# A change to a kernel

A Trainium2 kernel in Tile. Each change is traced through the code before it is run; then its result is given, and at the end why.

## The inputs

From the reference program:

~~~python
D_MODEL = 2048
BATCH = 1
SEQ = 256
DEPTH = 2
D_ATTN = D_MODEL
D_SSM = D_MODEL
D_MIX = D_ATTN + D_SSM
HEAD_DIM = 128
N_HEADS_ATTN = D_ATTN // HEAD_DIM
N_KV_GROUPS = 2
HEADS_PER_GROUP = N_HEADS_ATTN // N_KV_GROUPS
KV_WIDTH = N_KV_GROUPS * HEAD_DIM
CMP_BLOCK = 32
CMP_STRIDE = 16
CMP_RATIO = CMP_BLOCK // CMP_STRIDE
CMP_HIDDEN = 256
SLC_BLOCK = 64
N_SELECT = 16
WINDOW = 512
Q_BLOCK = 128
ROPE_THETA = 10000.0
NEG_INF = -1e30
SEL_FORCED = 1e4
SSM_HEAD_DIM = 64
N_HEADS_SSM = D_SSM // SSM_HEAD_DIM
N_SSM_GROUPS = 8
SSM_HEADS_PER_GROUP = N_HEADS_SSM // N_SSM_GROUPS
D_STATE = 128
CONV_WIDTH = 4
CONV_DIM = D_SSM + 2 * N_SSM_GROUPS * D_STATE
SSD_CHUNK = 256
PROJ_WIDTHS = (D_ATTN, KV_WIDTH, KV_WIDTH, KV_WIDTH, KV_WIDTH, KV_WIDTH, KV_WIDTH,
               3 * N_HEADS_ATTN, D_ATTN, CONV_DIM, N_HEADS_SSM, D_SSM)
D_PROJ = sum(PROJ_WIDTHS)
POS_OFFSET_MAX = 4096
kernel_name = "hymba_nsa_mamba2_hybrid"
_first_inputs = setup_inputs
~~~

The reference program's inputs, by name, type and shape:

~~~text
x: float32 [1, 256, 2048]
positions: int32 [1, 256]
norm_w: float32 [2, 2048]
w_in: float32 [2, 2048, 11856]
cmp_pe_k: float32 [2, 32, 128]
cmp_w1_k: float32 [2, 32, 128, 256]
cmp_w2_k: float32 [2, 256, 128]
cmp_pe_v: float32 [2, 32, 128]
cmp_w1_v: float32 [2, 32, 128, 256]
cmp_w2_v: float32 [2, 256, 128]
conv_w: float32 [2, 4, 4096]
conv_b: float32 [2, 4096]
dt_bias: float32 [2, 32]
a_log: float32 [2, 32]
d_skip: float32 [2, 32]
norm_attn_w: float32 [2, 2048]
norm_ssm_w: float32 [2, 2048]
w_out: float32 [2, 4096, 2048]
final_norm_w: float32 [2048]
~~~

## The kernel

This version passes the check below.

~~~python
from contextlib import ExitStack
import numpy as np
import concourse.bacc as bacc
import concourse.bass as bass
import concourse.tile as tile
from concourse import mybir
from concourse._compat import with_exitstack
from concourse.bass_utils import run_bass_kernel_spmd
F32 = mybir.dt.float32
F32R = mybir.dt.float32r
I32 = mybir.dt.int32
AF = mybir.ActivationFunctionType
OP = mybir.AluOpType
SEQ, DM, DEPTH = 256, 2048, 2
NK = DM // 128
EPS = 1e-6
NEG = -1e30
O_Q, O_KC, O_VC, O_KS, O_VS, O_KW, O_VW = 0, 2048, 2304, 2560, 2816, 3072, 3328
O_GATE, O_ZA, O_X, O_B, O_C, O_DT, O_ZS = 3584, 3632, 5680, 7728, 8752, 9776, 9808
P_NW, P_CW, P_CB, P_DS, P_NA, P_NS = 0, 16, 144, 176, 192, 208
P_PE, P_DTB, P_AL, P_FN, NP_ = 224, 288, 320, 352, 368
C_ID, C_MK, C_M2, C_CM, C_RV, C_E, C_I4, C_IF, C_SG, NC_ = 0, 128, 512, 768, 800, 801, 833, 865, 866, 867
def coltiles():
    t = [("gd", 0)]
    for g in range(8):
        t += [("C", g), ("B", g), ("x", 2 * g), ("x", 2 * g + 1), ("z", 2 * g), ("z", 2 * g + 1)]
    t += [("kc", 0), ("kc", 1), ("vc", 0), ("vc", 1)]
    t += [("ks", 0), ("kw", 0), ("ks", 1), ("kw", 1), ("q", 0), ("q", 1)]
    t += [("vs", 0), ("vw", 0), ("vs", 1), ("vw", 1)]
    for p in range(8):
        if p < 7:
            t += [("q", 2 * p + 2), ("q", 2 * p + 3)]
        t += [("za", 2 * p), ("za", 2 * p + 1)]
    return t
COL0 = {"C": O_C, "B": O_B, "x": O_X, "z": O_ZS, "kc": O_KC, "vc": O_VC, "ks": O_KS,
        "kw": O_KW, "vs": O_VS, "vw": O_VW, "q": O_Q, "za": O_ZA}
def items():
    out = []
    n = 0
    s = None
    for kind, i in coltiles():
        for hf in range(2):
            out.append(("p", kind, i, hf))
            if kind == "kc" and s is None:
                s = 0
            if s is not None:
                s += 1
                while n < 32 and s > 7 and n < (s - 7) * 32 // 13:
                    out.append(("w", n // 16, n % 16))
                    n += 1
    tail = out[-4:]
    del out[-4:]
    for half in range(2):
        for d in range(NK):
            out += [("o", d, 2 - 2 * half, half), ("o", d, 3 - 2 * half, half)]
            if half == 0 and d == 1:
                out += tail
    return out
ITEMS = items()
WITEMS = [it for it in ITEMS if it[0] != "w"]
NS = len(WITEMS)
NW1 = 32
@with_exitstack
def body(ctx: ExitStack, tc: tile.TileContext, wst, w1, xin, pos, w2, par, con, y):
    nc = tc.nc
    ACT, DVE, PE, POOL = nc.scalar, nc.vector, nc.tensor, nc.gpsimd
    NR, NH, NL, LH, LL = 5, 4, 4, 2, 2
    pp = ctx.enter_context(tc.tile_pool(name="pp", bufs=1))
    qq = ctx.enter_context(tc.tile_pool(name="qq", bufs=1, space=bass.MemoryType.PSUM))
    ctx.enter_context(tc.manual_schedule())
    cnt = [0]
    def sb(shape, tag, dt=F32, bufs=1):
        cnt[0] += 1
        return pp.tile(shape, dt, tag=tag, name=f"{tag}_{cnt[0]}", bufs=bufs)
    def pst(tag, shape=(128, 512), bufs=1):
        cnt[0] += 1
        return qq.tile(list(shape), F32, tag=tag, name=f"p{tag}_{cnt[0]}", bufs=bufs)
    def act(out, in_, f=AF.Copy, **kw):
        ACT.activation(out, in_, f, **kw)
    def tt(out, a, b, op):
        DVE.tensor_tensor(out, a, b, op=op)
    def stt(out, a, s, b, op0, op1):
        DVE.scalar_tensor_tensor(out, a, s, b, op0=op0, op1=op1)
    def f(ap):
        return ap.bitcast(F32)
    def lo(out, full, hi):
        tt(out, full, f(hi), OP.subtract)
    def mm(out, lhsT, rhs, start, stop):
        PE.matmul(out, lhsT, rhs, start=start, stop=stop, skip_group_check=True)
    def mm3(out, ah, al, bh, bl, start, stop):
        mm(out, ah, bh, start, False)
        mm(out, ah, bl, False, False)
        mm(out, al, bh, False, stop)
    raw, hi_t, lo_t = {}, {}, {}
    state = {"dma": 0, "hi": 0, "lo": 0}
    def pump_dma():
        while state["dma"] < min(state["lo"] + NR, DEPTH * NS):
            d = state["dma"]
            raw[d] = sb([128, 1024], "wr", bufs=NR)
            nc.sync.dma_start(raw[d], wst[d])
            state["dma"] += 1
    def split(i):
        while state["hi"] < min(i + LH + 1, DEPTH * NS):
            j = state["hi"]
            state["hi"] += 1
            hi_t[j] = sb([128, 1024], "wh", F32R, bufs=NH)
            act(hi_t[j], raw[j])
        while state["lo"] < min(i + LL + 1, DEPTH * NS):
            j = state["lo"]
            state["lo"] += 1
            lo_t[j] = sb([128, 1024], "wl", F32R, bufs=NL)
            lo(lo_t[j], raw[j], hi_t[j])
            pump_dma()
    xT = sb([128, NK, SEQ], "xT")
    cst = sb([128, NC_], "con")
    prm = sb([128, NP_], "par")
    attn = sb([128, NK, SEQ], "att")
    reg = attn.rearrange("p a b -> p (a b)")
    posi = sb([128, SEQ], "sin").bitcast(I32)
    nc.gpsimd.dma_start(posi, bass.AP(tensor=pos.tensor, offset=pos.offset, ap=[[0, 128], [1, SEQ]]))
    def pump_one():
        d = state["dma"]
        raw[d] = sb([128, 1024], "wr", bufs=NR)
        nc.sync.dma_start(raw[d], wst[d])
        state["dma"] += 1
    pump_one()
    nc.sync.dma_start(prm, par[0])
    for c in range(4):
        nc.sync.dma_start(xT[:, 4 * c:4 * c + 4], xin[:, 4 * c:4 * c + 4])
        if c in (0, 2):
            pump_one()
    nc.sync.dma_start(cst, con)
    pump_dma()
    ident = cst[:, C_ID:C_ID + 128]
    mk3 = cst[:, C_MK:C_MK + 384]
    ones = cst[:, C_MK + 128:C_MK + 256]
    tri = cst[:, C_MK:C_MK + 128]
    m2 = cst[:, C_M2:C_M2 + 256].rearrange("p (a b) -> p a b", a=2)
    cm = cst[:, C_CM:C_CM + 32].rearrange("p (a b) -> p a b", a=2)
    rv = cst[:, C_RV:C_RV + 1]
    i4 = cst[:, C_I4:C_I4 + 32]
    eps = sb([128, 1], "eps")
    DVE.memset(eps, EPS)
    sq = [None]
    cosT = sb([128, SEQ], "cos")
    sinT = [None]
    def rope_tables():
        for _ in range(40):
            yield
        x, r = (sb([128, 512], "Q", bufs=2) for _ in range(2))
        ang, n, r = x[:, 0:256], x[:, 256:512], r[:, 0:256]
        DVE.tensor_copy(ang, posi)
        sinT[0] = sn = sb([128, SEQ], "sin")
        yield
        DVE.tensor_scalar(ang, ang, cst[:, C_IF:C_IF + 1], None, op0=OP.mult)
        MG = 12582912.0
        DVE.tensor_scalar(n, ang, float(np.float32(1 / (2 * np.pi))), MG, op0=OP.mult, op1=OP.add)
        DVE.tensor_scalar(n, n, -MG, None, op0=OP.add)
        yield
        rest = 2 * np.pi
        parts = []
        for bits in (7, 12, 12, 24):
            e = np.floor(np.log2(abs(rest)))
            q = 2.0 ** (e - bits + 1)
            c = np.round(rest / q) * q if bits < 24 else float(np.float32(rest))
            parts.append(float(c))
            rest -= c
        src = ang
        for c in parts:
            stt(r, n, -c, src, OP.mult, OP.add)
            src = r
        PI = float(np.nextafter(np.float32(np.pi), np.float32(0)))
        DVE.tensor_scalar(r, r, PI, -PI, op0=OP.min, op1=OP.max)
        yield
        act(sn, r, AF.Sin)
        act(ang, r, AF.Sin, scale=0.5)
        yield
        tt(ang, ang, ang, OP.mult)
        DVE.tensor_scalar(cosT, ang, -2.0, 1.0, op0=OP.mult, op1=OP.add)
        DVE.tensor_scalar(sn, sn, cst[:, C_SG:C_SG + 1], None, op0=OP.mult)
    eR = sb([64, 32], "eR", F32R)
    KT = [sb([128, 2, 2, 272], f"KT{g}", F32R) for g in range(2)]
    VC = [sb([96, 128], f"VC{g}", F32R) for g in range(2)]
    PC = [None]
    for t in KT:
        POOL.memset(f(t[:, :, 0, 256:272]), 0.0)
    for t in VC:
        POOL.memset(f(t), 0.0)
    cs = sb([128, 2, 32], "cs")
    dts = sb([128, 2, 32], "dts")
    gates = sb([128, 2, 48], "gates")
    def rms(srcs, n, v, y0):
        ps = pst("t", bufs=2)
        for j, a in enumerate(srcs):
            mm(ps[:, :256], ones, a, j == 0, j == len(srcs) - 1)
        yield
        act(v, ps[:, :256], AF.Identity, scale=1.0 / n, bias=eps)
        act(y0, v, AF.Ln)
        act(y0, y0, AF.Exp, scale=-0.5)
        yield
        stt(v, v, -0.5, y0, OP.mult, OP.mult)
        tt(v, v, y0, OP.mult)
        stt(v, v, 1.5, y0, OP.add, OP.mult)
    def sumsq(x_ap, first):
        if first:
            sq[0] = sb([128, 256], "SQ")
            act(sq[0], x_ap, AF.Square)
        else:
            t = sb([128, 256], "ev")
            act(t, x_ap, AF.Square)
            POOL.tensor_tensor(sq[0], sq[0], t, op=OP.add)
    sides = []
    pending = []
    def tick():
        for s in list(sides):
            try:
                next(s)
            except StopIteration:
                sides.remove(s)
    def after(fn):
        pending.append(fn)
    rr = [None]
    def rmul(dst):
        POOL.tensor_tensor(dst, dst, rr[0], op=OP.mult)
    def evac(ps, dst, mul=True):
        t = sb([128, 256], "ev")
        act(t, ps[:, 256:512])
        tt(dst, ps[:, :256], t, OP.add)
        if mul:
            rmul(dst)
    def scaled(src, wcol, dst):
        act(dst[:, :256], src, scale=wcol)
        stt(dst[:, 256:], src, wcol, f(dst[:, :256]), OP.mult, OP.subtract)
    def rope(u, c, s):
        n = u.shape[-1]
        t = sb([128, 256], "rt")
        t = t[:, :n] if len(u.shape) == 2 else t[:, :u.shape[1] * n].rearrange("p (a b) -> p a b", b=n)
        tt(t[0:64], u[64:128], s[64:128], OP.mult)
        tt(t[64:128], u[0:64], s[0:64], OP.mult)
        tt(u, u, c, OP.mult)
        tt(u, u, t, OP.add)
    wz = sb([128, 512], "za", F32R)
    POOL.memset(f(wz), 0.0)
    pz = pst("b1")
    for _ in range(14):
        mm(pz, wz[:, 0:128], wz, True, True)
    h = [None] * NK
    split(-LH)
    for k in range(NK):
        if k == 8:
            split(1 - LH)
        h[k] = sb([128, 512], f"h{k}", F32R)
        scaled(xT[:, k], prm[:, P_NW + k:P_NW + k + 1], h[k])
    def first_sums():
        for c in (1024, 2048, 3072):
            tt(reg[:, 0:1024], reg[:, 0:1024], reg[:, c:c + 1024], OP.add)
            yield
        tt(reg[:, 0:512], reg[:, 0:512], reg[:, 512:1024], OP.add)
    sqs = [reg[:, 0:256], reg[:, 256:512]]
    for L in range(DEPTH):
        hn, sn = "hs"[L % 2], "sh"[L % 2]
        nxt = [None] * NK
        ms = [None] * NK
        V = [[None] * 2 for _ in range(2)]
        C = {}
        w1t = []
        def pump_w1(n):
            while len(w1t) < min(n, NW1):
                t = sb([128, 2, 256], "V", bufs=4)
                nc.sync.dma_start(t, w1[L * NW1 + len(w1t)])
                w1t.append(t)
        def gd_side(G):
            while not rr:
                yield
            rmul(G)
            if L == 0:
                act(eR, cst[0:64, C_E:C_E + 32])
            yield
            if L == 0:
                sides.append(rope_tables())
            yield
            ps = pst("t", bufs=2).rearrange("p (a b) -> p a b", a=4)
            for b in range(2):
                PE.transpose(ps[:, b, :], G[:, b * 128:b * 128 + 128], ident)
            yield
            x, e, z, q = (reg[:, 3584 + 64 * j:3648 + 64 * j].rearrange("p (a b) -> p a b", a=2) for j in range(4))
            ea = reg[:, 3840:3872]
            tt(x, ps[:, 0:2, 64:96], prm[:, None, P_DTB:P_DTB + 32].to_broadcast([128, 2, 32]), OP.add)
            act(gates, ps[:, 0:2, 0:48], AF.Exp, scale=-1.0)
            stt(e, x, -1.0, x, OP.mult, OP.max)
            yield
            act(e, e, AF.Exp, scale=-1.0)
            act(ea, prm[:, P_AL:P_AL + 32], AF.Exp)
            yield
            DVE.tensor_scalar(gates, gates, 1.0, None, op0=OP.add)
            DVE.reciprocal(gates, gates)
            gv = gates.rearrange("p a (h b) -> p a h b", b=3)
            DVE.tensor_scalar(gv[:, 0, :, 0], gv[:, 0, :, 0], rv, None, op0=OP.mult)
            yield
            DVE.tensor_scalar(z, e, 2.0, None, op0=OP.add)
            DVE.reciprocal(z, z)
            tt(z, z, e, OP.mult)
            tt(e, z, z, OP.mult)
            DVE.tensor_scalar(q, e, 1.0 / 15, None, op0=OP.mult)
            for k in (13, 11, 9, 7, 5, 3):
                stt(q, q, 1.0 / k, e, OP.add, OP.mult)
            stt(q, q, 1.0, z, OP.add, OP.mult)
            DVE.tensor_scalar(q, q, 2.0, None, op0=OP.mult)
            stt(dts, x, 0.0, q, OP.max, OP.add)
            stt(z, dts, -1.0, ea[:, None, :].to_broadcast([128, 2, 32]), OP.mult, OP.mult)
            yield
            yield
            ps = pst("t", bufs=2)
            mm(ps[0:32, 0:256], z[:, 0, :], mk3[:, 0:256], True, False)
            mm(ps[0:32, 128:256], z[:, 1, :], tri, False, True)
            yield
            cT = sb([128, 256], "rt")[0:32]
            cum2 = C["cum2"] = sb([96, 512], "PC", F32R)[0:64, 0:256]
            act(cum2[0:32], ps[0:32, :256])
            act(cT, ps[0:32, :256])
            yield
            lo(cum2[32:64], cT, cum2[0:32])
            ps = pst("t", bufs=2)
            for b in range(2):
                PE.transpose(ps[:, b * 32:b * 32 + 32], cT[:, b * 128:b * 128 + 128], ident[0:32, 0:32])
            yield
            DVE.tensor_copy(cs, ps[:, 0:64].rearrange("p (a b) -> p a b", a=2))
        def conv_side(U, dst, ct):
            while not rr:
                yield
            rmul(U)
            yield
            w = prm[:, P_CW + 4 * ct:P_CW + 4 * ct + 4]
            DVE.tensor_scalar(dst, U, w[:, 3:4], prm[:, P_CB + ct:P_CB + ct + 1], op0=OP.mult, op1=OP.add)
            for tap in (2, 1, 0):
                s = 3 - tap
                stt(dst[:, s:], U[:, :256 - s], w[:, tap:tap + 1], dst[:, s:], OP.mult, OP.add)
        def ssm_side(g, CV):
            yield
            act(CV, CV, AF.Silu)
            yield
            yield
            cb = pst("b1")
            Bm, Cm = CV[:, 1], CV[:, 0]
            mm(cb[:, 0:256], Bm[:, 0:128], Cm, True, True)
            mm(cb[:, 256:384], Bm[:, 128:256], Cm[:, 128:256], True, True)
            px = pst("t", bufs=2).rearrange("p (b c) -> p b c", b=2)
            for b in range(2):
                for c in range(2):
                    PE.transpose(px[:, b, c * 128:c * 128 + 128], CV[:, 2 + c, b * 128:b * 128 + 128], ident)
            yield
            pc = pst("b2", (128, 1024)).rearrange("p (h l) -> p h l", h=4)
            for hh in range(4):
                mm(pc[:, hh], eR[:, 4 * g + hh:4 * g + hh + 1].to_broadcast([64, 128]), C["cum2"], True, True)
            E = sb([128, 1536], "B", bufs=2).rearrange("p (h l) -> p h l", h=4)
            cbm = reg[:, 1536:1920]
            tt(cbm, cb[:, :384], mk3, OP.mult)
            xdt = reg[:, 2048:2560].rearrange("p (b h c) -> p b h c", b=2, h=4)
            tt(xdt, px.rearrange("p b (h c) -> p b h c", h=4),
               dts[:, :, 4 * g:4 * g + 4, None].to_broadcast([128, 2, 4, 64]), OP.mult)
            yield
            for hh in range(4):
                c = 4 * g + hh
                act(E[:, hh, 0:256], pc[:, hh], AF.Relu, scale=-1.0, bias=cs[:, 0, c:c + 1])
                act(E[:, hh, 256:384], pc[:, hh, 128:256], AF.Relu, scale=-1.0, bias=cs[:, 1, c:c + 1])
                if hh == 1:
                    yield
            yield
            act(E, E, AF.Exp, scale=-1.0)
            yield
            tt(E, E, cbm[:, None, :].to_broadcast([128, 4, 384]), OP.mult)
            yield
            yield
            py = pst("o").rearrange("p (c l) -> p c l", c=2)
            for c in range(2):
                for j in range(2):
                    mm(py[64 * j:64 * j + 64, c], xdt[:, 0, 2 * c + j], E[:, 2 * c + j, 0:256], True, False)
                for j in range(2):
                    mm(py[64 * j:64 * j + 64, c, 128:256], xdt[:, 1, 2 * c + j], E[:, 2 * c + j, 256:384],
                       False, True)
            yield
            a = reg[:, 2560:3072].rearrange("p (c l) -> p c l", c=2)
            for c in range(2):
                stt(a[:, c], CV[:, 2 + c], prm[:, P_DS + 2 * g + c:P_DS + 2 * g + c + 1], py[:, c],
                    OP.mult, OP.add)
            tt(a, a, CV[:, 4:6], OP.mult)
            yield
            s = reg[:, 3072:3584].rearrange("p (c l) -> p c l", c=2)
            act(s, a, AF.Square)
            yield
            tt(s[:, 0], s[:, 0], s[:, 1], OP.add)
            yield
            yield
            m = reg[:, 3584:4096].rearrange("p (c l) -> p c l", c=2)
            r = s[:, 1]
            yield from rms([s[:, 0]], 256, r, m[:, 1])
            yield
            for c in range(2):
                k = 2 * g + c
                stt(m[:, c], a[:, c], prm[:, P_NS + k:P_NS + k + 1], r, OP.mult, OP.mult)
            yield
            for c in range(2):
                k = 2 * g + c
                ms[k] = sb([128, 512], f"{sn}{k}", F32R)
                act(ms[k][:, :256], m[:, c])
            yield
            for c in range(2):
                k = 2 * g + c
                lo(ms[k][:, 256:], m[:, c], ms[k][:, :256])
        def build_U(u, g, kv):
            U = C["U", kv]
            pe = prm[:, P_PE + 32 * kv:P_PE + 32 * kv + 32]
            yield
            DVE.tensor_copy(U[:, 16:32, g, 15], pe[:, 16:32])
            v = u.rearrange("p (c i) -> p i c", i=16)
            for r in range(2):
                n = 16 - r
                tt(U[:, r * 16:r * 16 + 16, g, 0:n], v[:, :, r:16],
                   pe[:, r * 16:r * 16 + 16, None].to_broadcast([128, 16, n]), OP.add)
        def cmp_side(kv, acc):
            s = sb([128, 256], "uu", bufs=3)
            act(s, acc[:, :256])
            yield
            yield
            ps = pst("t", bufs=2)
            for b in range(2):
                mm(ps[:, b * 32:b * 32 + 32], s[:, b * 128:b * 128 + 128], i4, True, True)
            yield
            hd = sb([128, 2, 32], "hd")
            act(hd, ps[:, 0:64].rearrange("p (a b) -> p a b", a=2), AF.Silu)
            yield
            yield
            wc = C["w2"][:, 2 * kv:2 * kv + 2]
            ps = pst("t", bufs=2)
            if kv == 0:
                for b in range(2):
                    mm(ps[:, 0:32], wc[:, b], hd[:, b], b == 0, b == 1)
                yield
                u = sb([128, 2, 16], "cu")
                act(u, ps[:, 0:32].rearrange("p (a b) -> p a b", a=2))
                bc = [t[:, None, 31::16].to_broadcast([128, 2, 15]) for t in (cosT, sinT[0])]
                rope(u[:, :, 0:15], bc[0], bc[1])
                yield
                for g in range(2):
                    act(KT[g][:, 0, 0, 256:271], u[:, g, 0:15])
                    lo(KT[g][:, 1, 0, 256:271], u[:, g, 0:15], KT[g][:, 0, 0, 256:271])
                C["kcmp"] = 1
            else:
                for g in range(2):
                    for b in range(2):
                        mm(ps[0:16, g * 128:g * 128 + 128], hd[:, b, g * 16:g * 16 + 16], wc[:, b],
                           b == 0, b == 1)
                yield
                for g in range(2):
                    act(VC[g][0:16], ps[0:16, g * 128:g * 128 + 128])
                    act(VC[g][32:48], ps[0:16, g * 128:g * 128 + 128])
                yield
                for g in range(2):
                    lo(VC[g][64:80], ps[0:16, g * 128:g * 128 + 128], VC[g][0:16])
                C["vcmp"] = 1
        def k_side(u, g, b):
            yield
            rope(u, cosT, sinT[0])
            yield
            u = u.rearrange("p (a b) -> p a b", a=2)
            c = slice(128 * b, 128 * b + 128)
            act(KT[g][:, 0, :, c], u)
            yield
            lo(KT[g][:, 1, :, c], u, KT[g][:, 0, :, c])
        def v_side(u, g, b):
            yield
            yield
            V[g][b] = sb([128, 2, 2, 128], "V", F32R, bufs=4)
            ps = pst("t", bufs=2)
            for t in range(2):
                PE.transpose(ps[:, t * 128:t * 128 + 128], u[:, t * 128:t * 128 + 128], ident)
            yield
            p3 = ps[:, 0:256].rearrange("p (a b) -> p a b", a=2)
            act(V[g][b][:, :, 0], p3)
            yield
            lo(V[g][b][:, :, 1], p3, V[g][b][:, :, 0])
            C["nv"] = C.get("nv", 0) + 1
        def q_side(u, Q, p):
            yield
            rope(u, cosT, sinT[0])
            yield
            act(Q[:, 0], u)
            yield
            lo(Q[:, 1], u, Q[:, 0])
            if p is not None:
                sides.append(att_side(p, (C["Q", 2 * p], C["Q", 2 * p + 1])))
        SC = -float(128 ** -0.5)
        def att_side(p, Q):
            g = p // 4
            kt = KT[g]
            while "w1v" not in C:
                yield
            S = sb([128, 2, 800], "A")
            nm = sb([128, 2, 2, 3], "nm", bufs=2)
            sm = sb([128, 2, 2, 3], "sm", bufs=2)
            def scores(hh):
                s0 = pst("b1")
                for i, (a, b) in enumerate(((0, 0), (0, 1), (1, 0))):
                    mm(s0[:, :272], Q[hh][:, a, 0:128], kt[:, b, 0, :], i == 0, i == 2)
                s1 = pst("b2", (128, 1024))
                for i, (a, b) in enumerate(((0, 0), (0, 1), (1, 0))):
                    mm(s1[:, 0:272], Q[hh][:, a, 128:256], kt[:, b, 0, :], i == 0, i == 2)
                    mm(s1[:, 512:768], Q[hh][:, a, 128:256], kt[:, b, 1, 0:256], i == 0, i == 2)
                return s0, s1.rearrange("p (a b) -> p a b", a=2)
            def views(hh):
                s = S[:, hh]
                return [s[:, 0:128], s[:, 128:256], s[:, 256:272],
                        s[:, 272:528].rearrange("p (a b) -> p a b", a=2),
                        s[:, 528:784].rearrange("p (a b) -> p a b", a=2), s[:, 784:800]]
            def ttr(o, i, m, acc):
                DVE.tensor_tensor_reduce(out=o, in0=i, in1=m, op0=OP.add, op1=OP.min, scale=SC,
                                         scalar=3e38, accum_out=acc)
            def masked(hh, s0, s1):
                v = views(hh)
                ins = [(s0[:, 0:128], m2[:, 1]), (s0[:, 128:256], m2[:, 1]), (s0[:, 256:272], cm[:, 0]),
                       (s1[:, :, 0:128], m2), (s1[:, :, 128:256], m2), (s1[:, 0, 256:272], cm[:, 1])]
                for j, (i, m) in enumerate(ins):
                    ttr(v[j], i, m, nm[:, hh, j // 3, j % 3:j % 3 + 1])
            def expo(hh):
                v = views(hh)
                for j in range(6):
                    act(v[j], v[j], AF.Exp, scale=-1.0, bias=nm[:, hh, j // 3, j % 3:j % 3 + 1],
                        accum_out=sm[:, hh, j // 3, j % 3:j % 3 + 1])
            while "kcmp" not in C:
                yield
            s = scores(0)
            yield
            masked(0, *s)
            yield
            s = scores(1)
            expo(0)
            yield
            masked(1, *s)
            yield
            expo(1)
            yield
            DVE.reciprocal(sm, sm)
            gp = gates.rearrange("p a (h b) -> p h a b", b=3)[:, 2 * p:2 * p + 2]
            perm = (1, 2, 0)
            for j in range(3):
                tt(sm[:, :, :, j], sm[:, :, :, j], gp[:, :, :, perm[j]], OP.mult)
            w = S[:, :, 0:256].rearrange("p h (k c) -> p h k c", k=2)
            tt(w, w, sm[:, :, 0, 0:2, None].to_broadcast([128, 2, 2, 128]), OP.mult)
            for hh in range(2):
                for k in range(2):
                    w = S[:, hh, 272 + 256 * k:528 + 256 * k]
                    act(w, w, scale=sm[:, hh, 1, k:k + 1])
            for t, o in ((0, 256), (1, 784)):
                w = S[:, :, o:o + 16]
                tt(w, w, sm[:, :, t, 2:3].to_broadcast([128, 2, 16]), OP.mult)
            yield
            while C.get("nv", 0) < 4 or "vcmp" not in C:
                yield
            PH = sb([128, 1536], "B", F32R, bufs=2)
            PL = sb([128, 1536], "B", F32R, bufs=2)
            pts = []
            for k in range(2):
                pt = pst("t", bufs=2)
                for hh in range(2):
                    PE.transpose(pt[:, hh * 256:hh * 256 + 128], S[:, hh, 128 * k:128 * k + 128], ident)
                    PE.transpose(pt[:, hh * 256 + 128:hh * 256 + 256],
                                 S[:, hh, 272 + 256 * k:272 + 256 * k + 128], ident)
                pts.append(pt)
            yield
            for k in range(2):
                act(PH[:, 512 * k:512 * k + 512], pts[k])
            yield
            for k in range(2):
                c = slice(512 * k, 512 * k + 512)
                lo(PL[:, c], pts[k], PH[:, c])
            yield
            pt = pst("t", bufs=2)
            for k in range(2):
                for hh in range(2):
                    PE.transpose(pt[:, k * 256 + hh * 128:k * 256 + hh * 128 + 128],
                                 S[:, hh, 400 + 256 * k:528 + 256 * k], ident)
            pk = pst("t", bufs=2)
            for hh in range(2):
                for t, o in ((0, 256), (1, 784)):
                    PE.transpose(pk[0:16, hh * 256 + 128 * t:hh * 256 + 128 * t + 128],
                                 S[:, hh, o:o + 16], ident)
            yield
            c = slice(1024, 1536)
            act(PH[:, c], pt)
            pcc = PC[0]
            act(pcc[0:16], pk[0:16])
            act(pcc[64:80], pk[0:16])
            yield
            lo(PL[:, c], pt, PH[:, c])
            lo(pcc[32:48], pk[0:16], pcc[0:16])
            yield
            o = pst("o")
            for k in range(2):
                vv = V[g][k]
                c = slice(512 * k, 512 * k + 512)
                mm3(o, vv[:, 0, 0], vv[:, 0, 1], PH[:, c], PL[:, c], k == 0, False)
            mm(o, VC[g], pcc, False, False)
            o2 = o.rearrange("p (h q) -> p h q", h=2)[:, :, 128:256]
            for k in range(2):
                vv = V[g][k]
                c = slice(1024 + 256 * k, 1280 + 256 * k)
                hv = PH[:, c].rearrange("p (h q) -> p h q", h=2)
                lv = PL[:, c].rearrange("p (h q) -> p h q", h=2)
                mm3(o2, vv[:, 1, 0], vv[:, 1, 1], hv, lv, False, k == 1)
            yield
            a = reg[:, 512 * p:512 * p + 512]
            while ("zs", p) not in C:
                yield
            za = C["za", p]
            tt(a, o, za, OP.mult)
            POOL.tensor_tensor(za, a, a, op=OP.mult)
            if p == 0:
                sq[0] = sb([128, 256], "SQ")
                POOL.tensor_tensor(sq[0], za[:, 0:256], za[:, 256:512], op=OP.add)
            else:
                for j in range(2):
                    POOL.tensor_tensor(sq[0], sq[0], za[:, 256 * j:256 * j + 256], op=OP.add)
            if p == 7:
                yield
                r = sb([128, 256], "uu", bufs=3)
                yield from rms([sq[0]], DM, r, sb([128, 256], "uu", bufs=3))
                yield
                for k in range(NK + 2):
                    if k < NK:
                        stt(attn[:, k], attn[:, k], prm[:, P_NA + k:P_NA + k + 1], r, OP.mult, OP.mult)
                    if 0 < k <= NK:
                        ma[k - 1] = sb([128, 512], f"{hn}{k - 1}", F32R)
                        act(ma[k - 1][:, :256], attn[:, k - 1])
                    if k > 1:
                        lo(ma[k - 2][:, 256:], attn[:, k - 2], ma[k - 2][:, :256])
                    yield
                if L + 1 < DEPTH:
                    C["prm"] = sb([128, NP_], "par")
                    nc.gpsimd.dma_start(C["prm"], par[L + 1])
        ma = [None] * NK
        def on_coltile(kind, i, ps):
            if kind == "gd":
                G = sb([128, 512], "za")[:, 0:256]
                evac(ps, G, False)
                sides.append(gd_side(G))
            elif kind in ("C", "B", "x"):
                g = i // 2 if kind == "x" else i
                if kind == "C":
                    if g % 2:
                        t = reg[:, 0:1536]
                    else:
                        t = sb([128, 1600], "A")[:, 0:1536]
                    C["CV"] = t.rearrange("p (a b) -> p a b", a=6)
                U = sb([128, 256], "uu", bufs=3)
                evac(ps, U, False)
                ct = {"C": 24 + i, "B": 16 + i, "x": i}[kind]
                s = {"C": 0, "B": 1, "x": 2 + i % 2}[kind]
                sides.append(conv_side(U, C["CV"][:, s], ct))
            elif kind == "z":
                evac(ps, C["CV"][:, 4 + i % 2])
                if i % 2:
                    sides.append(ssm_side(i // 2, C["CV"]))
            elif kind in ("kc", "vc"):
                if i == 0 and kind == "kc":
                    C["w2"] = sb([128, 4, 128], "za")
                    nc.gpsimd.dma_start(C["w2"], w2[L])
                    pump_w1(4)
                    for j, X in ((1, sb([128, 1600], "A")), (0, sb([128, 1536], "B", bufs=2))):
                        C["U", j] = X[:, 0:1024].rearrange("p (r g n) -> p r g n", r=32, g=2)
                u = sb([128, 256], "uu", bufs=3)
                evac(ps, u)
                sides.append(build_U(u, i, int(kind == "vc")))
            elif kind in ("ks", "kw", "vs", "vw"):
                u = sb([128, 256], "uu", bufs=3)
                evac(ps, u)
                sides.append((k_side if kind[0] == "k" else v_side)(u, i, int(kind[1] == "w")))
            elif kind == "q":
                if i == 0:
                    PC[0] = sb([96, 512], "PC", F32R)
                    POOL.memset(f(PC[0]), 0.0)
                u = sb([128, 256], "uu", bufs=3)
                evac(ps, u)
                C["Q", i] = sb([128, 2, 256], "Q", F32R, bufs=2)
                sides.append(q_side(u, C["Q", i], i // 2 if i % 2 else None))
            elif kind == "za":
                if i % 2 == 0:
                    C["za", i // 2] = sb([128, 512], "za")
                z = C["za", i // 2]
                evac(ps, z[:, 256 * (i % 2):256 * (i % 2) + 256])
                if i % 2:
                    def zs(z=z, p=i // 2):
                        yield
                        act(z, z, AF.Silu)
                        C["zs", p] = 1
                    sides.append(zs())
        slot = -1
        for it in ITEMS:
            if it[0] == "w":
                kv, j = it[1], it[2]
                if j == 0:
                    C["acc"] = pst("b2", (128, 1024)) if kv == 0 else pst("o")
                acc = C["acc"]
                U = C["U", kv].rearrange("p r g n -> p r (g n)")
                rw = w1t[16 * kv + j]
                for m in range(2):
                    q = 2 * (j % 2) + m
                    mm(acc[32 * q:32 * q + 32, 0:256], U[:, 2 * j + m], rw[:, m], j < 2, j > 13)
                pump_w1(16 * kv + j + 5)
                if j == 15:
                    sides.append(cmp_side(kv, acc))
                    if kv:
                        C["w1v"] = 1
                continue
            slot += 1
            i = L * NS + slot
            if it[0] == "p":
                first, last = it[3] == 0, it[3] == 1
                src = h[8 * it[3]:8 * it[3] + 8]
            else:
                d, kq = it[1:3]
                first, last = kq % 2 == 0, kq % 2 == 1
                src = ms[8 * kq - 16:8 * kq - 8] if kq >= 2 else ma[8 * kq:8 * kq + 8]
            if first:
                ps = pst("pj", bufs=2)
            wh = hi_t[i].rearrange("p (k c) -> p k c", k=8)
            wl = lo_t[i].rearrange("p (k c) -> p k c", k=8)
            for k in range(8):
                mm(ps, wh[:, k], src[k], first and k == 0, False)
                mm(ps[:, 0:256], wl[:, k], src[k][:, 0:256], False, last and k == 7)
            split(i)
            if slot == 0:
                rr[:] = []
                rt_ = sb([128, 256], "rr")
                rgen = rms(sqs, DM, rt_, sb([128, 256], "uu", bufs=3))
            if L == 0 and slot < 2:
                for c in (2 * slot, 2 * slot + 1):
                    act(reg[:, 1024 * c:1024 * c + 1024], xT[:, 4 * c:4 * c + 4].rearrange("p a b -> p (a b)"),
                        AF.Square)
                if slot:
                    sides.append(first_sums())
            if slot == (0 if L else 6):
                next(rgen)
            if slot == (1 if L else 7):
                for _ in rgen:
                    pass
                rr.append(rt_)
            todo, pending[:] = list(pending), []
            for fn in todo:
                fn()
            tick()
            if last:
                if it[0] == "p":
                    after(lambda kind=it[1], j=it[2], ps=ps: on_coltile(kind, j, ps))
                else:
                    def fin(d=it[1], half=it[3], ps=ps):
                        tt(xT[:, d], xT[:, d], ps[:, 0:256], OP.add)
                        tt(xT[:, d], xT[:, d], ps[:, 256:512], OP.add)
                        if not half:
                            return
                        if d < NK - 1:
                            sumsq(xT[:, d], d == 0)
                        else:
                            t = sb([128, 256], "ev")
                            act(t, xT[:, d], AF.Square)
                            C["sqs"] = [sq[0], t]
                        if L + 1 < DEPTH:
                            nxt[d] = sb([128, 512], f"{sn}{d}", F32R)
                            scaled(xT[:, d], C["prm"][:, P_NW + d:P_NW + d + 1], nxt[d])
                        else:
                            act(xT[:, d], xT[:, d], scale=prm[:, P_FN + d:P_FN + d + 1])
                    after(fin)
        for fn in pending:
            fn()
        pending[:] = []
        while sides:
            tick()
        h, sqs = nxt, C["sqs"]
        if L + 1 < DEPTH:
            prm = C["prm"]
    r = sb([128, 256], "rr")
    for _ in rms(sqs, DM, r, sb([128, 256], "uu", bufs=3)):
        pass
    for c in range(8):
        eng = POOL if c in (2, 5) else DVE
        x2 = xT[:, 2 * c:2 * c + 2]
        eng.tensor_tensor(x2, x2, r[:, None, :].to_broadcast([128, 2, 256]), op=OP.mult)
        nc.sync.dma_start(y[:, 2 * c:2 * c + 2], x2)
def constants():
    c = np.zeros((128, NC_), np.float32)
    i = np.arange(128)
    tri = (i[:, None] <= i[None, :]).astype(np.float32)
    c[:, C_ID:C_ID + 128] = np.eye(128)
    c[:, C_MK:C_MK + 128] = tri
    c[:, C_MK + 128:C_MK + 256] = 1.0
    c[:, C_MK + 256:C_MK + 384] = tri
    c[:, C_M2 + 128:C_M2 + 256] = np.where(i[None, :] <= i[:, None], 0.0, NEG)
    for b in range(2):
        t = i + 128 * b
        n = np.arange(16)
        ok = (16 * n[None, :] + 31 <= t[:, None]) & (n[None, :] < 15)
        c[:, C_CM + 16 * b:C_CM + 16 * b + 16] = np.where(ok, 0.0, NEG)
    c[:, C_RV] = i >= 31
    for r in range(64):
        c[r, C_E + r % 32] = 1.0
    for r in range(128):
        c[r, C_I4 + r % 32] = 1.0
    c[:, C_IF] = np.tile((10000.0 ** (-np.arange(64, dtype=np.float64) / 64)).astype(np.float32), 2)
    c[:, C_SG] = np.where(i < 64, 1.0, -1.0)
    return c
def pack_weights(w_in, w_out):
    out = np.empty((DEPTH * NS, 128, 1024), np.float32)
    for l in range(DEPTH):
        wi = w_in[l].reshape(2, 8, 128, -1)
        wo = w_out[l].reshape(4, 8, 128, -1)
        for n, it in enumerate(WITEMS):
            d3 = out[l * NS + n].reshape(128, 8, 128)
            if it[0] == "p":
                kind, i, hf = it[1:]
                if kind == "gd":
                    d3[:] = 0.0
                    d3[:, :, 0:48] = wi[hf][:, :, O_GATE:O_GATE + 48].transpose(1, 0, 2)
                    d3[:, :, 64:96] = wi[hf][:, :, O_DT:O_DT + 32].transpose(1, 0, 2)
                else:
                    c = COL0[kind] + 128 * i
                    d3[:] = wi[hf][:, :, c:c + 128].transpose(1, 0, 2)
            else:
                d, kq = it[1], it[2]
                d3[:] = wo[kq][:, :, 128 * d:128 * d + 128].transpose(1, 0, 2)
    return out
def pack_w1(w1k, w1v):
    w = np.stack([w1k, w1v], 1).reshape(DEPTH * NW1, 2, 128, 256)
    return np.ascontiguousarray(w.transpose(0, 2, 1, 3))
def cols(v):
    return v.reshape(-1, 128).T
def pack_params(norm_w, pe_k, pe_v, conv_w, conv_b, dt_bias, a_log, d_skip,
                norm_attn_w, norm_ssm_w, final_norm_w):
    p = np.zeros((DEPTH, 128, NP_), np.float32)
    for l in range(DEPTH):
        q = p[l]
        q[:, P_NW:P_NW + 16] = cols(norm_w[l])
        q[:, P_CW:P_CW + 128] = conv_w[l].reshape(4, 32, 128).transpose(2, 1, 0).reshape(128, 128)
        q[:, P_CB:P_CB + 32] = cols(conv_b[l])
        q[:, P_DS:P_DS + 16] = cols(np.repeat(d_skip[l], 64))
        q[:, P_NA:P_NA + 16] = cols(norm_attn_w[l])
        q[:, P_NS:P_NS + 16] = cols(norm_ssm_w[l])
        q[:, P_PE:P_PE + 32] = pe_k[l].T
        q[:, P_PE + 32:P_PE + 64] = pe_v[l].T
        q[:, P_DTB:P_DTB + 32] = dt_bias[l][None, :]
        q[:, P_AL:P_AL + 32] = a_log[l][None, :]
        q[:, P_FN:P_FN + 16] = cols(final_norm_w)
    return p
def layout(x, positions, norm_w, w_in, cmp_pe_k, cmp_w1_k, cmp_w2_k, cmp_pe_v, cmp_w1_v, cmp_w2_v,
           conv_w, conv_b, dt_bias, a_log, d_skip, norm_attn_w, norm_ssm_w, w_out, final_norm_w):
    A = lambda v: np.asarray(v)
    return [
        pack_weights(A(w_in), A(w_out)),
        pack_w1(A(cmp_w1_k), A(cmp_w1_v)),
        np.ascontiguousarray(A(x)[0].T.reshape(NK, 128, SEQ).transpose(1, 0, 2)),
        np.ascontiguousarray(A(positions)[0]),
        np.ascontiguousarray(np.stack([A(cmp_w2_k), A(cmp_w2_v)], 1).reshape(DEPTH, 4, 128, 128).transpose(0, 2, 1, 3)),
        pack_params(A(norm_w), A(cmp_pe_k), A(cmp_pe_v), A(conv_w), A(conv_b),
                    A(dt_bias), A(a_log), A(d_skip), A(norm_attn_w), A(norm_ssm_w), A(final_norm_w)),
        constants(),
    ]
_NAMES = ("wst", "w1", "xin", "pos", "w2", "par", "con")
def kernel(**inputs):
    arrays = layout(**inputs)
    nc = bacc.Bacc("TRN2", target_bir_lowering=False, num_devices=1)
    aps = [nc.dram_tensor(n, a.shape, mybir.dt.from_np(a.dtype), kind="ExternalInput").ap()
           for n, a in zip(_NAMES, arrays)]
    y = nc.dram_tensor("y", (128, NK, SEQ), F32, kind="ExternalOutput").ap()
    with tile.TileContext(nc) as tc:
        body(tc, *aps, y)
    if not nc.is_finalized():
        nc.finalize()
    r = run_bass_kernel_spmd(nc, [dict(zip(_NAMES, arrays))], core_ids=[0])
    out = np.asarray(r.results[0]["y"])
    return np.ascontiguousarray(out.transpose(2, 1, 0).reshape(1, SEQ, DM))
~~~

## The check

Each version is built for the chip and then run in the instruction-level simulator with its race detector on. The run must end, and the outputs must be finite and agree with the reference within bounds. A version can fail by a data race, a semaphore race, a deadlock, NaN or inf, wrong values, a read of memory that it has not written, or a refusal by the build. The simulator fills memory that was never written with NaN and refuses most reads of bytes that still belong to an earlier tile. Tile gives a tile its slot at its first write; tiles of one tag take their slots in the order in which the code first writes them, while other ready work may be reordered; a deadlock over slots is found when the kernel is built.

## Change 1, to the kernel above

~~~diff
--- before.py
+++ after.py
@@ -38,7 +38,9 @@
     out = []
     n = 0
     s = None
-    for kind, i in coltiles():
+    tiles = coltiles()
+    out += [("p",) + t + (hf,) for hf in range(2) for t in tiles[:2]]
+    for kind, i in tiles[2:]:
         for hf in range(2):
             out.append(("p", kind, i, hf))
             if kind == "kc" and s is None:
@@ -64,6 +66,7 @@
 def body(ctx: ExitStack, tc: tile.TileContext, wst, w1, xin, pos, w2, par, con, y):
     nc = tc.nc
     ACT, DVE, PE, POOL = nc.scalar, nc.vector, nc.tensor, nc.gpsimd
+    RS, RA = 5, 1
     NR, NH, NL, LH, LL = 5, 4, 4, 2, 2
     pp = ctx.enter_context(tc.tile_pool(name="pp", bufs=1))
     qq = ctx.enter_context(tc.tile_pool(name="qq", bufs=1, space=bass.MemoryType.PSUM))
@@ -99,17 +102,19 @@
             raw[d] = sb([128, 1024], "wr", bufs=NR)
             nc.sync.dma_start(raw[d], wst[d])
             state["dma"] += 1
-    def split(i):
+    def split(i, part=1024):
         while state["hi"] < min(i + LH + 1, DEPTH * NS):
             j = state["hi"]
             state["hi"] += 1
             hi_t[j] = sb([128, 1024], "wh", F32R, bufs=NH)
-            act(hi_t[j], raw[j])
+            for c in range(0, 1024, part):
+                act(hi_t[j][:, c:c + part], raw[j][:, c:c + part])
         while state["lo"] < min(i + LL + 1, DEPTH * NS):
             j = state["lo"]
             state["lo"] += 1
             lo_t[j] = sb([128, 1024], "wl", F32R, bufs=NL)
-            lo(lo_t[j], raw[j], hi_t[j])
+            for c in range(0, 1024, part):
+                lo(lo_t[j][:, c:c + part], raw[j][:, c:c + part], hi_t[j][:, c:c + part])
             pump_dma()
     xT = sb([128, NK, SEQ], "xT")
     cst = sb([128, NC_], "con")
@@ -117,18 +122,23 @@
     attn = sb([128, NK, SEQ], "att")
     reg = attn.rearrange("p a b -> p (a b)")
     posi = sb([128, SEQ], "sin").bitcast(I32)
-    nc.gpsimd.dma_start(posi, bass.AP(tensor=pos.tensor, offset=pos.offset, ap=[[0, 128], [1, SEQ]]))
     def pump_one():
         d = state["dma"]
         raw[d] = sb([128, 1024], "wr", bufs=NR)
         nc.sync.dma_start(raw[d], wst[d])
         state["dma"] += 1
+    def load_x(a, b):
+        nc.sync.dma_start(xT[:, a:b], xin[:, a:b])
     pump_one()
     nc.sync.dma_start(prm, par[0])
-    for c in range(4):
-        nc.sync.dma_start(xT[:, 4 * c:4 * c + 4], xin[:, 4 * c:4 * c + 4])
-        if c in (0, 2):
-            pump_one()
+    load_x(0, 4)
+    load_x(4, 8)
+    pump_one()
+    load_x(8, 12)
+    pump_one()
+    load_x(12, 16)
+    pump_one()
+    pump_one()
     nc.sync.dma_start(cst, con)
     pump_dma()
     ident = cst[:, C_ID:C_ID + 128]
@@ -141,6 +151,7 @@
     i4 = cst[:, C_I4:C_I4 + 32]
     eps = sb([128, 1], "eps")
     DVE.memset(eps, EPS)
+    lnw = sb([128, 1], "lnw")
     sq = [None]
     cosT = sb([128, SEQ], "cos")
     sinT = [None]
@@ -247,15 +258,17 @@
     h = [None] * NK
     split(-LH)
     for k in range(NK):
-        if k == 8:
-            split(1 - LH)
+        if k in (8, 12):
+            split(k // 4 - 1 - LH, 512)
         h[k] = sb([128, 512], f"h{k}", F32R)
         scaled(xT[:, k], prm[:, P_NW + k:P_NW + k + 1], h[k])
-    def first_sums():
-        for c in (1024, 2048, 3072):
-            tt(reg[:, 0:1024], reg[:, 0:1024], reg[:, c:c + 1024], OP.add)
-            yield
-        tt(reg[:, 0:512], reg[:, 0:512], reg[:, 512:1024], OP.add)
+    xf = xT.rearrange("p a b -> p (a b)")
+    for c in (0, 1024, 2048):
+        POOL.tensor_tensor(reg[:, c:c + 1024], xf[:, c:c + 1024], xf[:, c:c + 1024], op=OP.mult)
+        if c == 1024:
+            POOL.tensor_tensor(reg[:, 0:1024], reg[:, 0:1024], reg[:, 1024:2048], op=OP.add)
+    split(3 - LH, 512)
+    nc.gpsimd.dma_start(posi, bass.AP(tensor=pos.tensor, offset=pos.offset, ap=[[0, 128], [1, SEQ]]))
     sqs = [reg[:, 0:256], reg[:, 256:512]]
     for L in range(DEPTH):
         hn, sn = "hs"[L % 2], "sh"[L % 2]
@@ -302,8 +315,10 @@
             tt(z, z, e, OP.mult)
             tt(e, z, z, OP.mult)
             DVE.tensor_scalar(q, e, 1.0 / 15, None, op0=OP.mult)
+            yield
             for k in (13, 11, 9, 7, 5, 3):
                 stt(q, q, 1.0 / k, e, OP.add, OP.mult)
+            yield
             stt(q, q, 1.0, z, OP.add, OP.mult)
             DVE.tensor_scalar(q, q, 2.0, None, op0=OP.mult)
             stt(dts, x, 0.0, q, OP.max, OP.add)
@@ -330,6 +345,9 @@
                 yield
             rmul(U)
             yield
+            while C.get("conv") == slot:
+                yield
+            C["conv"] = slot
             w = prm[:, P_CW + 4 * ct:P_CW + 4 * ct + 4]
             DVE.tensor_scalar(dst, U, w[:, 3:4], prm[:, P_CB + ct:P_CB + ct + 1], op0=OP.mult, op1=OP.add)
             for tap in (2, 1, 0):
@@ -694,6 +712,7 @@
                         C["zs", p] = 1
                     sides.append(zs())
         slot = -1
+        acc_of = {}
         for it in ITEMS:
             if it[0] == "w":
                 kv, j = it[1], it[2]
@@ -721,26 +740,36 @@
                 first, last = kq % 2 == 0, kq % 2 == 1
                 src = ms[8 * kq - 16:8 * kq - 8] if kq >= 2 else ma[8 * kq:8 * kq + 8]
             if first:
-                ps = pst("pj", bufs=2)
+                acc_of[it[1:3] if it[0] == "p" else d] = pst("o") if slot == 1 else pst("pj", bufs=2)
+            ps = acc_of[it[1:3] if it[0] == "p" else d]
             wh = hi_t[i].rearrange("p (k c) -> p k c", k=8)
             wl = lo_t[i].rearrange("p (k c) -> p k c", k=8)
             for k in range(8):
                 mm(ps, wh[:, k], src[k], first and k == 0, False)
                 mm(ps[:, 0:256], wl[:, k], src[k][:, 0:256], False, last and k == 7)
+            if slot == 3:
+                for fn in pending:
+                    fn()
+                pending[:] = []
             split(i)
             if slot == 0:
                 rr[:] = []
                 rt_ = sb([128, 256], "rr")
                 rgen = rms(sqs, DM, rt_, sb([128, 256], "uu", bufs=3))
-            if L == 0 and slot < 2:
-                for c in (2 * slot, 2 * slot + 1):
-                    act(reg[:, 1024 * c:1024 * c + 1024], xT[:, 4 * c:4 * c + 4].rearrange("p a b -> p (a b)"),
-                        AF.Square)
-                if slot:
-                    sides.append(first_sums())
-            if slot == (0 if L else 6):
+            if L == 0 and slot == 0:
+                split(2)
+                act(reg[:, 3072:4096], xf[:, 3072:4096], AF.Square)
+            if L == 0 and slot == 1:
+                tt(reg[:, 2048:3072], reg[:, 2048:3072], reg[:, 3072:4096], OP.add)
+            if L == 0 and slot == 3:
+                act(lnw, eps, AF.Ln)
+                tt(reg[:, 0:1024], reg[:, 0:1024], reg[:, 2048:3072], OP.add)
+                tt(reg[:, 0:512], reg[:, 0:512], reg[:, 512:1024], OP.add)
+            if slot == (0 if L else RS):
                 next(rgen)
-            if slot == (1 if L else 7):
+            if slot == (1 if L else RS + RA):
+                next(rgen)
+            if slot == (1 if L else RS + RA + 1):
                 for _ in rgen:
                     pass
                 rr.append(rt_)
~~~

### Trace

1. The diff in order.
 - `items()`: the first four entries become gd/0, C/0, gd/1, C/1. The rest keeps its order.
 - `RS, RA = 5, 1`: constants for the L0 norm slots.
 - `split(i, part)`: the same `wh`/`wl` tiles, written in halves when `part=512`.
 - Prologue DMAs reordered, with five `pump_one` calls and `posi` loaded later.
 - New [128,1] tile `lnw`.
 - Prologue: split calls at k=8 and 12, and squares of `xT` on POOL into `reg`. `first_sums` is removed.
 - `gd_side`: two extra `yield`s around the series loop.
 - `conv_side`: a gate on `C["conv"]` and `slot`.
 - Main loop: `acc_of` dictionary, tag `o` at slot 1, pending run early at slot 3, extra `split(2)`, squares and sums placed in slots 0, 1 and 3, and a three-part `rgen`.

2. Packing order. `WITEMS` derives from `ITEMS`, and `pack_weights` walks `WITEMS`, so host and kernel agree. Slots: 0 gd/0, 1 C/0, 2 gd/1, 3 C/1, 4-5 B, 6-7 x0, 8-9 x1, 10-11 z0, 12-13 z1. B onward stands at the same slots as before.

3. `split`. The prologue calls are split(-2), split(-1), split(0), split(1), so j = 0, 1, 2, 3 fill the four `wh` and four `wl` slots. Slot 0 then calls `split(2)` for j=4, which takes the slot of j=0. The readers of j=0 are the slot-0 matmuls, issued just above, so it closes. Raw data: five `pump_one` calls fill NR=5, and each `pump_dma` refill follows the `lo` that read the freed raw tile.

4. PSUM. Banks: t 2, b1 1, b2 2, o 1, pj 2, eight in all. At slot 1 the C group takes `pst("o")` while gd holds a `pj`, so the two open groups sit in different banks and neither start flag clears the other's written-bits (the Trainium skill's PSUM page gives the whole 2 KiB bank as the zero region). Slot 2 finds gd again through `acc_of[("gd", 0)]`. C's `o` is evacuated in slot 4, and the next `o` in L0 is `py` in `ssm_side`, much later. For "o" items the key is `d`, renewed at each first half.

5. Norm sums. POOL squares 0:1024 and 1024:2048, adds the second into the first, and squares 2048:3072. Slot 0 writes 3072:4096 on ACT, slot 1 adds that into 2048:3072, and slot 3 folds into 0:1024 and then 0:512. `next(rgen)` in slot 5 reads `sqs` after this. All of `reg` is written before each read.

6. `rms` has two yields of its own. L0: matmuls in slot 5, activations in slot 6, final steps and `rr.append` in slot 7. L1: slot 0 first part; slot 1 second `next`, then the loop ends it. So in L0 `rr` becomes non-empty in slot 7, before that slot's `tick()`.

7. `uu` tag, three slots. In L0 the first writes are U of C (slot 4), `y0` (slot 6), U of B (slot 6, after `next(rgen)`), U of x0 (slot 8). `y0` is last read in slot 7, so its slot is free for x0. Convs run C at 8, B at 9, x0 at 10, x1 at 11, which suits x1's evacuation in slot 10. `slot` is the enclosing local and changes each item, so the gate opens again. Silu of CV comes at tick 15, after all four convs.

8. `gd_side` in L0. Appended in slot 3, it idles on `while not rr` until tick 7. Do two more yields still leave its products ready for their readers? Ticks by hand:
 - 7 `rmul(G)` and `eR`; 8 rope appended; 9 transposes; 10 `x`, `e`; 11 Exp; 12 gates reciprocal;
 - 13 `z`, `e`, first `q`, new yield; 14 series loop, new yield; 15 `dts` and `z`;
 - 16 the bare second yield; 17 the cumsum matmuls;
 - 18 `act(cum2[0:32], ...)`; 19 `lo(cum2[32:64], cT, cum2[0:32])` and transposes; 20 `DVE.tensor_copy(cs, ...)`.
 Without the two yields these last three fall at 16, 17 and 18.

9. `ssm_side(0)`. z1's second half is slot 13; `after` defers `on_coltile` to slot 14, where it appends the generator before `tick()`. Tick 14 stops at the first yield; 15 does Silu; 16 stops at the second bare yield; 17 does `cb` and `px`; 18 does
 `mm(pc[:, hh], eR[...].to_broadcast([64, 128]), C["cum2"], True, True)`.
 Weight items do not tick and occur only after kc, so they do not shift this.

10. Comparing the two. `gd_side` stands before `ssm_side` in `sides`, so in tick 18 `C["cum2"]` exists (no KeyError) and rows 0:32 are written first. But `cum2` is `[0:64, 0:256]`, and the matmul contracts over 64 rows. Rows 32:64 are written only by `lo` in tick 19. Could an earlier writer cover them? The tile is a fresh `sb([96, 512], "PC", F32R)`; the other user of tag `PC` is `PC[0]` with its memset at q item 0, far later in L0. Nothing has written those rows under this tile.

11. Can dependency tracking repair it? The `lo` is traced after the matmul, so it becomes a write after a read, and the matmul goes first. `eR` is 1.0 at row c and at row 32+c, so an unwritten row enters `pc` directly. A second case follows: tick 19 uses `bias=cs[:, 0, c:c + 1]` while `cs` is first written in tick 20. In L0 `cs` is also unwritten then.

12. L1 differs: `rr` is ready at slot 1, so `gd_side` starts at tick 3; the `lo` lands at 15 and `cs` at 16, before ticks 18 and 19. The fault is confined to layer 0, the first to run. `dts` (tick 15) precedes its use at 18.

13. Remaining places: `lnw` is written and never read; the POOL multiplies take SBUF operands only; `posi` is loaded before `rope_tables` reads it.

14. Ranking. The first fault met is the layer-0 read of `cum2[32:64]` at tick 18, one tick before its write; the read of `cs` at tick 19 comes next. Both are fixed by code order and hold on every schedule. NaN would spread from there, yet the root and first event is the read of unwritten memory. The forecast is a failure of that kind.

Verdict before the run: it reads memory that it has not written, or goes out of bounds (chance of passing: 4 in 100).

### Result

The version read memory that it had not written, or went out of bounds.

~~~text
RuntimeError: Attempt to read data for sbuf tensor PC_138_735 (id: 127) accessed memory that's partially uninitialized
~~~

## Trying a fix

Steps 8 to 11 found this fault: the message's PC_138_735 fits `cum2`, the tag `PC` tile whose rows 32:64 are read in tick 18 and written in tick 19. The two bare yields before the cumsum must pay for the two added ones; this also cures the later `cs` read.

~~~diff
--- before.py
+++ after.py
@@ -324,6 +324,4 @@
             stt(dts, x, 0.0, q, OP.max, OP.add)
             stt(z, dts, -1.0, ea[:, None, :].to_broadcast([128, 2, 32]), OP.mult, OP.mult)
-            yield
-            yield
             ps = pst("t", bufs=2)
             mm(ps[0:32, 0:256], z[:, 0, :], mk3[:, 0:256], True, False)
~~~

In layer 0 the cumsum matmuls return to tick 15, `cum2` to ticks 16 and 17, `cs` to tick 18, ahead of the reads in ticks 18 and 19. The series stays split over ticks 13, 14 and 15. The matmuls follow the write of `z` in the same tick, ordered by its dependency, and tag `t` keeps two slots. The failed run reached only layer 0, so a later fault could still show, but the counts of slots and banks point to a pass. Chance of passing: 88 in 100.

The patched version passed the check.

The run confirms that layer 0's order is restored; the patched version was not run on a chip. The patch cures the fault and keeps the split series. "must pay" is too strong: with one bare `yield` removed, `lo` falls at 18 and `cs` at 19, each still traced before its reader. Given up is the gap between `z` and the cumsum matmuls, now in one tick. `ssm_side` still relies on tick counts for `cum2`, `cs` and `dts`.

## Why change 1 failed

The rule comes from the check, which refuses a read of unwritten memory; the tick order comes from the code. In the passing kernel only the count protected these lines: `lo` at tick 17 before the matmul at 18, and the `cs` copy at 18 before the bias read at 19. No flag ties `ssm_side` to `gd_side`.

A chip would likely give wrong values (inferred, not run): the matmul is issued ahead of the write and adds stale bytes through `eR`'s 1.0 at row 32+c.

The trace in hindsight. The forecast of the trace was right. Steps 8 to 11 decided it, and they hold: the hand-counted ticks put the matmul one tick before the `lo`. The result settles that nothing else had written all of the rows read. The second fault, the bias read of `cs` one tick before its first write, was not reached by the failing run; the patched version lacks it, because the copy is back at tick 18. Step 7's `uu` slots raised no deadlock in the build, which the failing version also got through. The values behind step 4's choice of banks and the `conv` gate are supported by the patched version's pass, in the simulator only.

To carry over. When a `yield` is added to one generator in a tick-driven schedule, recount the tick of each later write against the reads in other generators that have no flag to wait on, in every layer; where both fall in one tick, the order in `sides` decides.
